# Differential and forgetting attention: probability-times-value matmuls reordered into a high-part pass and a low-part pass with separate waits

A Trainium2 kernel in raw Bass, reviewed for correctness before it was run.

## The reference

~~~python
import jax, jax.numpy as jnp
from jax import lax
import numpy as np
import math
D_MODEL = 1024
BATCH = 1
SEQ = 1024
DEPTH = 1
GRID_W = 64
CTX_LEN = 256
D_MIX = D_MODEL
D_ATTN = D_MIX // 2
D_CONV = D_MIX - D_ATTN
HEAD_DIM = 64
N_HEADS = D_ATTN // HEAD_DIM
WIN_H = 8
WIN_W = 16
CONV_K = 3
ROPE_THETA = 10000.0
RMS_EPS = 1e-6
SPLIT_POINTS = (D_ATTN, 2 * D_ATTN, 3 * D_ATTN, 4 * D_ATTN,
                4 * D_ATTN + D_CONV, 4 * D_ATTN + 2 * D_CONV, 4 * D_ATTN + 3 * D_CONV)
D_IN = 4 * D_ATTN + 4 * D_CONV
def rmsnorm(x, g):
    xf = x.astype(jnp.float32)
    y = xf * lax.rsqrt(jnp.mean(xf * xf, axis=-1, keepdims=True) + RMS_EPS)
    return (y * g.astype(jnp.float32)).astype(x.dtype)
def adaln(cond, w_ada, b_ada):
    m = jax.nn.silu(cond) @ w_ada + b_ada
    return jnp.split(m, 3, axis=-1)
def heads(t):
    return t.reshape(*t.shape[:-1], N_HEADS, HEAD_DIM)
def axial_rope(t, n_cols):
    S = t.shape[1]
    nf = HEAD_DIM // 4
    inv = ROPE_THETA ** (-jnp.arange(nf, dtype=jnp.float32) / nf)
    pos = jnp.arange(S, dtype=jnp.int32)
    row = (pos // n_cols).astype(jnp.float32)
    col = (pos % n_cols).astype(jnp.float32)
    ang = jnp.stack([row[:, None] * inv, col[:, None] * inv], axis=1)
    cos = jnp.cos(ang)[:, None, :, None, :]
    sin = jnp.sin(ang)[:, None, :, None, :]
    tf = t.astype(jnp.float32).reshape(*t.shape[:-1], 2, 2, nf)
    rot = jnp.stack([-tf[..., 1, :], tf[..., 0, :]], axis=-2)
    return (tf * cos + rot * sin).reshape(t.shape).astype(t.dtype)
def neighbourhood_attention(q, k, v, kc, vc, rpb):
    Bn, S, H, Dh = q.shape
    rows = S // GRID_W
    wh = min(WIN_H, rows)
    scale = Dh ** -0.5
    q_plain = q.reshape(Bn, rows, GRID_W, H, Dh)
    q_rot = axial_rope(q, GRID_W).reshape(Bn, rows, GRID_W, H, Dh)
    k_rot = axial_rope(k, GRID_W).reshape(Bn, rows, GRID_W, H, Dh)
    v_g = v.reshape(Bn, rows, GRID_W, H, Dh)
    qi = jnp.arange(rows)
    row_start = jnp.clip(qi - wh // 2, 0, rows - wh)
    row_idx = row_start[:, None] + jnp.arange(wh)[None, :]
    k_rows = k_rot[:, row_idx]
    v_rows = v_g[:, row_idx]
    cols = jnp.arange(GRID_W)
    col_start = jnp.clip(cols - WIN_W // 2, 0, GRID_W - WIN_W)
    col_valid = (cols[None, :] >= col_start[:, None]) & (cols[None, :] < col_start[:, None] + WIN_W)
    dr = row_idx - qi[:, None] + (WIN_H - 1)
    dc = jnp.clip(cols[None, :] - cols[:, None] + (WIN_W - 1), 0, 2 * WIN_W - 2)
    bias = rpb[:, dr[:, None, :, None], dc[None, :, None, :]].astype(jnp.float32)
    s_lat = jnp.einsum('biqhd,birkhd->bhiqrk', q_rot, k_rows,
                       preferred_element_type=jnp.float32) * scale + bias
    s_lat = jnp.where(col_valid[:, None, :], s_lat, -jnp.inf)
    s_ctx = jnp.einsum('biqhd,blhd->bhiql', q_plain, kc,
                       preferred_element_type=jnp.float32) * scale
    n_lat = wh * GRID_W
    s = jnp.concatenate([s_lat.reshape(*s_lat.shape[:4], n_lat), s_ctx], axis=-1)
    p = jax.nn.softmax(s, axis=-1).astype(v.dtype)
    p_lat = p[..., :n_lat].reshape(s_lat.shape)
    p_ctx = p[..., n_lat:]
    o = (jnp.einsum('bhiqrk,birkhd->biqhd', p_lat, v_rows)
         + jnp.einsum('bhiql,blhd->biqhd', p_ctx, vc))
    return o.reshape(Bn, S, H * Dh)
def context_attention(qc, kc, vc):
    Bn, L, H, Dh = qc.shape
    s = jnp.einsum('blhd,bmhd->bhlm', qc, kc, preferred_element_type=jnp.float32) * (Dh ** -0.5)
    p = jax.nn.softmax(s, axis=-1).astype(vc.dtype)
    return jnp.einsum('bhlm,bmhd->blhd', p, vc).reshape(Bn, L, H * Dh)
def centred_short_conv(u, w, b):
    L = u.shape[1]
    pad = CONV_K // 2
    up = jnp.pad(u, ((0, 0), (pad, pad), (0, 0)))
    y = b
    for i in range(CONV_K):
        y = y + up[:, i:i + L] * w[i]
    return y
def gated_short_conv(u, bg, cg, zc, conv_w, conv_b):
    return bg * centred_short_conv(cg * u, conv_w, conv_b) * jax.nn.silu(zc)
def hybrid_layer(x, ctx, c, c_ctx, w_ada, b_ada, norm_g, w_in, q_norm_g, k_norm_g,
                 rpb, conv_w, conv_b, w_out, update_ctx):
    shift, scale, gate = adaln(c, w_ada, b_ada)
    shift_c, scale_c, gate_c = adaln(c_ctx, w_ada, b_ada)
    h = rmsnorm(x, norm_g) * (1 + scale[:, None]) + shift[:, None]
    hc = rmsnorm(ctx, norm_g) * (1 + scale_c) + shift_c
    q, k, v, za, u, bg, cg, zc = jnp.split(h @ w_in, SPLIT_POINTS, axis=-1)
    q = rmsnorm(heads(q), q_norm_g)
    k = rmsnorm(heads(k), k_norm_g)
    if update_ctx:
        qc, kc, vc, zac, uc, bgc, cgc, zcc = jnp.split(hc @ w_in, SPLIT_POINTS, axis=-1)
    else:
        kc, vc = jnp.split(hc @ w_in[:, D_ATTN:3 * D_ATTN], 2, axis=-1)
    kc = rmsnorm(heads(kc), k_norm_g)
    vc = heads(vc)
    attn = neighbourhood_attention(q, k, heads(v), kc, vc, rpb) * jax.nn.silu(za)
    conv = gated_short_conv(u, bg, cg, zc, conv_w, conv_b)
    x_new = x + gate[:, None] * (jnp.concatenate([attn, conv], axis=-1) @ w_out)
    if update_ctx:
        qc = rmsnorm(heads(qc), q_norm_g)
        attn_c = context_attention(qc, kc, vc) * jax.nn.silu(zac)
        conv_c = gated_short_conv(uc, bgc, cgc, zcc, conv_w, conv_b)
        ctx_new = ctx + gate_c * (jnp.concatenate([attn_c, conv_c], axis=-1) @ w_out)
    else:
        ctx_new = ctx
    return x_new, ctx_new
def first_inputs(seed: int = 0) -> dict:
    key = jax.random.key(seed)
    ks = jax.random.split(key, 14)
    f32 = jnp.float32
    x = jax.random.normal(ks[0], (BATCH, SEQ, D_MODEL), f32)
    c = jax.random.normal(ks[1], (BATCH, D_MODEL), f32)
    ctx = jax.random.normal(ks[2], (BATCH, CTX_LEN, D_MODEL), f32)
    c_ctx = jax.random.normal(ks[3], (D_MODEL,), f32)
    w_ada = jax.random.normal(ks[4], (DEPTH, D_MODEL, 3 * D_MODEL), f32) * (0.5 * D_MODEL ** -0.5)
    b_ada = jax.random.normal(ks[5], (DEPTH, 3 * D_MODEL), f32) * 0.01
    norm_g = 1.0 + 0.1 * jax.random.normal(ks[6], (DEPTH, D_MODEL), f32)
    w_in = jax.random.normal(ks[7], (DEPTH, D_MODEL, D_IN), f32) * D_MODEL ** -0.5
    q_norm_g = 1.0 + 0.1 * jax.random.normal(ks[8], (DEPTH, HEAD_DIM), f32)
    k_norm_g = 1.0 + 0.1 * jax.random.normal(ks[9], (DEPTH, HEAD_DIM), f32)
    rpb = 0.1 * jax.random.normal(ks[10], (DEPTH, N_HEADS, 2 * WIN_H - 1, 2 * WIN_W - 1), f32)
    conv_w = jax.random.normal(ks[11], (DEPTH, CONV_K, D_CONV), f32) * CONV_K ** -0.5
    conv_b = 0.01 * jax.random.normal(ks[12], (DEPTH, D_CONV), f32)
    w_out = jax.random.normal(ks[13], (DEPTH, D_MIX, D_MODEL), f32) * D_MIX ** -0.5
    return {"x": x, "c": c, "ctx": ctx, "c_ctx": c_ctx, "w_ada": w_ada, "b_ada": b_ada,
            "norm_g": norm_g, "w_in": w_in, "q_norm_g": q_norm_g, "k_norm_g": k_norm_g,
            "rpb": rpb, "conv_w": conv_w, "conv_b": conv_b, "w_out": w_out}
def first_block(x, c, ctx, c_ctx, w_ada, b_ada, norm_g, w_in, q_norm_g, k_norm_g,
              rpb, conv_w, conv_b, w_out):
    for l in range(DEPTH):
        x, ctx = hybrid_layer(x, ctx, c, c_ctx, w_ada[l], b_ada[l], norm_g[l], w_in[l],
                              q_norm_g[l], k_norm_g[l], rpb[l], conv_w[l], conv_b[l], w_out[l],
                              update_ctx=(l < DEPTH - 1))
    return x
MEM_LEN = 256
N_DIFF_HEADS = 4
DIFF_V_DIM = 2 * HEAD_DIM
N_FOX_HEADS = 8
N_MEM_HEADS = 4
MEM_HEAD_DIM = D_MODEL // N_MEM_HEADS
D_FF = 4 * D_MODEL
N_BUCKETS = 32
MAX_DISTANCE = 128
Q_BLOCK = 128
EPS = 1e-6
DIFF_QK_W = N_DIFF_HEADS * 2 * HEAD_DIM
DIFF_V_W = N_DIFF_HEADS * DIFF_V_DIM
FOX_W = N_FOX_HEADS * HEAD_DIM
IN_SPLITS = [DIFF_QK_W, DIFF_QK_W, DIFF_V_W, FOX_W, FOX_W, FOX_W, N_FOX_HEADS, D_MODEL, D_MODEL]
IN_COLS = int(sum(IN_SPLITS))
IN_OFFSETS = [int(v) for v in np.cumsum(IN_SPLITS)[:-1]]
def _rmsnorm(x, g):
    xf = x.astype(jnp.float32)
    y = xf * lax.rsqrt(jnp.mean(xf * xf, axis=-1, keepdims=True) + EPS)
    return (y * g.astype(jnp.float32)).astype(x.dtype)
def _split_heads(t, n_heads):
    b, s, _ = t.shape
    return t.reshape(b, s, n_heads, -1).transpose(0, 2, 1, 3)
def _merge_blocks(o):
    nb, b, h, qb, d = o.shape
    return o.transpose(1, 0, 3, 2, 4).reshape(b, nb * qb, h, d)
def _t5_bucket(dist):
    dist = jnp.maximum(dist, 0)
    max_exact = N_BUCKETS // 2
    d = jnp.maximum(dist, 1).astype(jnp.float32)
    large = max_exact + (jnp.log(d / max_exact) / math.log(MAX_DISTANCE / max_exact)
                         * (N_BUCKETS - max_exact)).astype(jnp.int32)
    large = jnp.minimum(large, N_BUCKETS - 1)
    return jnp.where(dist < max_exact, dist, large)
def _hybrid_mixer(h, w_in, b_forget, lq1, lk1, lq2, lk2, g_subln, rel_bias,
                  w_diff_out, w_fox_out, w_o, lambda_init):
    b, s, _ = h.shape
    proj = h @ w_in
    qa, ka, va, qb, kb, vb, fl, ga, gb = jnp.split(proj, IN_OFFSETS, axis=-1)
    qa = _split_heads(qa, 2 * N_DIFF_HEADS).reshape(b, N_DIFF_HEADS, 2, s, HEAD_DIM)
    ka = _split_heads(ka, 2 * N_DIFF_HEADS).reshape(b, N_DIFF_HEADS, 2, s, HEAD_DIM)
    qa1, qa2 = qa[:, :, 0], qa[:, :, 1]
    ka1, ka2 = ka[:, :, 0], ka[:, :, 1]
    va = _split_heads(va, N_DIFF_HEADS)
    lam = (jnp.exp(jnp.sum(lq1.astype(jnp.float32) * lk1.astype(jnp.float32)))
           - jnp.exp(jnp.sum(lq2.astype(jnp.float32) * lk2.astype(jnp.float32)))
           + lambda_init)
    qb = _split_heads(qb, N_FOX_HEADS)
    kb = _split_heads(kb, N_FOX_HEADS)
    vb = _split_heads(vb, N_FOX_HEADS)
    log_f = jax.nn.log_sigmoid(fl.astype(jnp.float32) + b_forget.astype(jnp.float32))
    cum = jnp.cumsum(log_f, axis=1).transpose(0, 2, 1)
    scale = HEAD_DIM ** -0.5
    table = rel_bias.astype(jnp.float32)
    k_pos = jnp.arange(s)
    def block(i):
        q0 = i * Q_BLOCK
        q_pos = q0 + jnp.arange(Q_BLOCK)
        dist = q_pos[:, None] - k_pos[None, :]
        causal = dist >= 0
        rel = jnp.transpose(table[_t5_bucket(dist)], (2, 0, 1))
        sl = lambda t: lax.dynamic_slice_in_dim(t, q0, Q_BLOCK, axis=2)
        s1 = jnp.einsum('bhqd,bhkd->bhqk', sl(qa1), ka1).astype(jnp.float32) * scale + rel
        s2 = jnp.einsum('bhqd,bhkd->bhqk', sl(qa2), ka2).astype(jnp.float32) * scale + rel
        a1 = jax.nn.softmax(jnp.where(causal, s1, -jnp.inf), axis=-1)
        a2 = jax.nn.softmax(jnp.where(causal, s2, -jnp.inf), axis=-1)
        oa = jnp.einsum('bhqk,bhkd->bhqd', (a1 - lam * a2).astype(va.dtype), va)
        c_q = lax.dynamic_slice_in_dim(cum, q0, Q_BLOCK, axis=2)
        sb = (jnp.einsum('bhqd,bhkd->bhqk', sl(qb), kb).astype(jnp.float32) * scale
              + (c_q[..., None] - cum[:, :, None, :]))
        pb = jax.nn.softmax(jnp.where(causal, sb, -jnp.inf), axis=-1)
        ob = jnp.einsum('bhqk,bhkd->bhqd', pb.astype(vb.dtype), vb)
        return oa, ob
    oa, ob = lax.map(block, jnp.arange(s // Q_BLOCK))
    ya = _rmsnorm(_merge_blocks(oa), g_subln) * (1.0 - lambda_init)
    ya = ya.reshape(b, s, DIFF_V_W)
    yb = _merge_blocks(ob).reshape(b, s, FOX_W)
    merged = jax.nn.sigmoid(ga) * (ya @ w_diff_out) + jax.nn.sigmoid(gb) * (yb @ w_fox_out)
    return merged @ w_o
def _memory_cross_attention(h, mem_n, w_q, w_kv, w_o):
    b, s, _ = h.shape
    q = _split_heads(h @ w_q, N_MEM_HEADS)
    k, v = jnp.split(mem_n @ w_kv, 2, axis=-1)
    k = _split_heads(k, N_MEM_HEADS)
    v = _split_heads(v, N_MEM_HEADS)
    sc = jnp.einsum('bhqd,bhkd->bhqk', q, k).astype(jnp.float32) * (MEM_HEAD_DIM ** -0.5)
    p = jax.nn.softmax(sc, axis=-1).astype(v.dtype)
    o = jnp.einsum('bhqk,bhkd->bhqd', p, v).transpose(0, 2, 1, 3).reshape(b, s, D_MODEL)
    return o @ w_o
def _sq_relu_mlp(h, w1, w2):
    a = jax.nn.relu(h @ w1)
    return (a * a) @ w2
def second_inputs(seed: int = 0) -> dict:
    key = jax.random.key(seed)
    ks = jax.random.split(key, 24)
    n = lambda k, shape, s: jax.random.normal(k, shape, jnp.float32) * s
    gain = lambda k, shape: 1.0 + 0.02 * jax.random.normal(k, shape, jnp.float32)
    L = DEPTH
    return {
        "x": n(ks[0], (BATCH, SEQ, D_MODEL), 1.0),
        "mem": n(ks[1], (BATCH, MEM_LEN, D_MODEL), 1.0),
        "w_in": n(ks[2], (L, D_MODEL, IN_COLS), D_MODEL ** -0.5),
        "b_forget": 3.0 + n(ks[3], (L, N_FOX_HEADS), 1.0),
        "lambda_q1": n(ks[4], (L, HEAD_DIM), 0.1),
        "lambda_k1": n(ks[5], (L, HEAD_DIM), 0.1),
        "lambda_q2": n(ks[6], (L, HEAD_DIM), 0.1),
        "lambda_k2": n(ks[7], (L, HEAD_DIM), 0.1),
        "g_subln": gain(ks[8], (L, DIFF_V_DIM)),
        "rel_bias": n(ks[9], (N_BUCKETS, N_DIFF_HEADS), 0.5),
        "w_diff_out": n(ks[10], (L, DIFF_V_W, D_MODEL), DIFF_V_W ** -0.5),
        "w_fox_out": n(ks[11], (L, FOX_W, D_MODEL), FOX_W ** -0.5),
        "w_o": n(ks[12], (L, D_MODEL, D_MODEL), D_MODEL ** -0.5),
        "g_mix": gain(ks[13], (L, D_MODEL)),
        "g_mem_q": gain(ks[14], (L, D_MODEL)),
        "g_mem_kv": gain(ks[15], (L, D_MODEL)),
        "w_q_mem": n(ks[16], (L, D_MODEL, D_MODEL), D_MODEL ** -0.5),
        "w_kv_mem": n(ks[17], (L, D_MODEL, 2 * D_MODEL), D_MODEL ** -0.5),
        "w_o_mem": n(ks[18], (L, D_MODEL, D_MODEL), D_MODEL ** -0.5),
        "g_mlp": gain(ks[19], (L, D_MODEL)),
        "w1": n(ks[20], (L, D_MODEL, D_FF), D_MODEL ** -0.5),
        "w2": n(ks[21], (L, D_FF, D_MODEL), D_FF ** -0.5),
        "g_final": gain(ks[22], (D_MODEL,)),
    }
def second_block(x, mem, w_in, b_forget, lambda_q1, lambda_k1, lambda_q2, lambda_k2, g_subln,
              rel_bias, w_diff_out, w_fox_out, w_o, g_mix, g_mem_q, g_mem_kv, w_q_mem,
              w_kv_mem, w_o_mem, g_mlp, w1, w2, g_final):
    for l in range(DEPTH):
        lambda_init = 0.8 - 0.6 * math.exp(-0.3 * l)
        x = x + _hybrid_mixer(_rmsnorm(x, g_mix[l]), w_in[l], b_forget[l], lambda_q1[l],
                              lambda_k1[l], lambda_q2[l], lambda_k2[l], g_subln[l], rel_bias,
                              w_diff_out[l], w_fox_out[l], w_o[l], lambda_init)
        x = x + _memory_cross_attention(_rmsnorm(x, g_mem_q[l]), _rmsnorm(mem, g_mem_kv[l]),
                                        w_q_mem[l], w_kv_mem[l], w_o_mem[l])
        x = x + _sq_relu_mlp(_rmsnorm(x, g_mlp[l]), w1[l], w2[l])
    return _rmsnorm(x, g_final)
def setup_inputs(seed=0):
    out = dict(first_inputs(seed))
    for name, value in second_inputs(seed + 1).items():
        if name != "x":
            out[name + "_2"] = value
    return out
def reference(
    x, c, ctx, c_ctx, w_ada, b_ada, norm_g, w_in, q_norm_g, k_norm_g, rpb, conv_w, conv_b,
    w_out, mem_2, w_in_2, b_forget_2, lambda_q1_2, lambda_k1_2, lambda_q2_2, lambda_k2_2,
    g_subln_2, rel_bias_2, w_diff_out_2, w_fox_out_2, w_o_2, g_mix_2, g_mem_q_2, g_mem_kv_2,
    w_q_mem_2, w_kv_mem_2, w_o_mem_2, g_mlp_2, w1_2, w2_2, g_final_2,
):
    x = first_block(
        x, c, ctx, c_ctx, w_ada, b_ada, norm_g, w_in, q_norm_g, k_norm_g, rpb, conv_w, conv_b,
        w_out,
    )
    return second_block(
        x, mem_2, w_in_2, b_forget_2, lambda_q1_2, lambda_k1_2, lambda_q2_2, lambda_k2_2,
        g_subln_2, rel_bias_2, w_diff_out_2, w_fox_out_2, w_o_2, g_mix_2, g_mem_q_2, g_mem_kv_2,
        w_q_mem_2, w_kv_mem_2, w_o_mem_2, g_mlp_2, w1_2, w2_2, g_final_2,
    )
_drawn_inputs = setup_inputs
def setup_inputs(seed=0):
    import zlib
    import numpy as np
    out = dict(_drawn_inputs(seed))
    spreads = {}
    factors = {'ctx': 3.772,
     'b_ada': 5.406,
     'q_norm_g': 8.0,
     'k_norm_g': 8.0,
     'rpb': 8.0,
     'conv_b': 8.0,
     'lambda_q1_2': 8.0,
     'lambda_k1_2': 3.299,
     'lambda_q2_2': 2.8,
     'g_subln_2': 7.045,
     'g_mix_2': 3.27,
     'g_mem_q_2': 8.0,
     'g_mem_kv_2': 8.0,
     'g_mlp_2': 8.674,
     'g_final_2': 8.732}
    for name, (base, spread) in spreads.items():
        noise = np.random.default_rng([zlib.crc32(name.encode()), seed]).standard_normal(out[name].shape)
        drawn = base * np.exp(spread * noise) if base else spread * noise
        out[name] = __import__('jax').numpy.asarray(drawn.astype(out[name].dtype))
    for name, factor in factors.items():
        out[name] = (out[name] * factor).astype(out[name].dtype)
    return out
~~~

## The kernel before

This version passed the check below.

Parts that the change does not touch are left out, as marked.

~~~python
import math
from contextlib import ExitStack
import numpy as np
import concourse.bass as bass
from concourse import mybir
F = mybir.dt.float32
R = mybir.dt.float32r
ALU = mybir.AluOpType
ACT = mybir.ActivationFunctionType
AX = mybir.AxisListType
P = 128
D = 1024
T = 1024
C = 256
KT = D // P
NT = T // P
CT = C // P
BANK = 512
HD = 64
GRID_W = 64
NEG = -1.0e30
EPS = 1e-6
BIG = 3.0e38
LAMBDA_INIT = 0.8 - 0.6 * math.exp(-0.3 * 0)
T_ATT = 0
T_OUT = T_ATT + 32
T_MIX = T_OUT + 8
T_MERGE = T_MIX + 40
T_WO = T_MERGE + 8
T_MEM = T_WO + 8
T_WOM = T_MEM + 24
T_MLP = T_WOM + 8
N_TILES = T_MLP + 64
FILL = {n: i for i, n in enumerate(
    ["x0", "ctx", "mix", "x1", "y", "merged", "x2", "mem", "memo", "x3"])}
NORM = {n: i for i, n in enumerate(["x0", "ctx", "x1", "mem", "x2", "x3", "final"])}
SCALED = {n: i for i, n in enumerate(["x0", "ctx", "x1", "x2", "mem", "x3"])}
LINEAR = {"out": 0, "wo": 1, "wom": 2}
H_GATE = 4 * 6
H_MQ = H_GATE + 4 * 8
V_NORM, V_MIXG, V_MEMQ, V_MEMKV, V_MLPG, V_FIN, V_BADA = 0, 8, 16, 24, 32, 40, 48
V_QG, V_KG, V_CW, V_CB, V_SUB, V_BF = 72, 73, 74, 86, 90, 91
V_COLS = V_BF + 8
C_ID, C_TRI, C_ONE, C_BD, C_PERM = 0, 128, 256, 384, 512
C_COLS = 640
SEMS = """small_in ada_in0 ada_in1 ada_used ada_rows ada_turned x_in rows_in rope_in fl_in toeplitz
# ... lines 47 to 59 left out
def program(nc, x_t, ctx_t, mem_t, cond_t, small, lam4, consts, rope, masks, rpb_pad, rel_rows,
            w_fl, w_ada, w_stream, y_t):
    ctx = ExitStack()
    with ctx:
        S = {n: ctx.enter_context(nc.semaphore(n)) for n in SEMS}
        def alloc(stack, name, shape, dt=F):
            return stack.enter_context(nc.sbuf_tensor(name, shape, dt))
# ... lines 67 to 87 left out
        ps = ctx.enter_context(nc.psum_tensor("ps", [P, 8 * BANK], F))
# ... lines 89 to 134 left out
        p8_hi = alloc(st4, "p8_hi", [P, NT, 2 * P], R)
        p8_lo = alloc(st4, "p8_lo", [P, NT, 2 * P], R)
        o2 = alloc(st4, "o2", [P, NT, P])
        cumq = alloc(st4, "cumq", [P, NT, 8])
# ... lines 139 to 192 left out
        negc_dram = nc.dram_tensor("negc_dram", [8, T], F).ap()
        band_dram = nc.dram_tensor("band_dram", [8, P, 14, GRID_W], F).ap()
        conv_dram = nc.dram_tensor("conv_dram", [P, 4, T], F).ap()
        strip_dram = nc.dram_tensor("strip_dram", [4, P, T], F).ap()
        gate_dram = nc.dram_tensor("gate_dram", [P, 16, T], F).ap()
        spill = [nc.dram_tensor(f"spill{j}", [P, KT, T], F).ap() for j in range(2)]
        NB = {"x0": (res, T, act_hi, act_lo, acc0b), "ctx": (ctxF, C, hc_hi, hc_lo, accc),
# ... lines 200 to 202 left out
        STAT_BANK = {"x0": 6, "ctx": 5, "x1": 6, "mem": 4, "x2": 6, "x3": 6, "final": 0}
        SQUARES = {"x1": pb, "x2": mo.rearrange("p t c -> p (t c)").rearrange("p (s t) -> p s t", s=2),
                   "x3": sq3}
        Q_TAKEN = {2: 0, 5: 1, 6: 2, 7: 3}
        GAIN = {"x1": V_MIXG, "mem": V_MEMKV, "x2": V_MEMQ, "x3": V_MLPG, "final": V_FIN}
        def gain(name, k):
            if name in ("x0", "ctx"):
                j = 0 if name == "x0" else 1
                return gs[:, k, j:j + 1]
            return vec[:, GAIN[name] + k:GAIN[name] + k + 1]
        def shift(name, k):
            if name in ("x0", "ctx"):
                j = 0 if name == "x0" else 1
                return mod[:, k, j:j + 1]
            return None
        def bank(b, c0=0, c1=BANK):
            return ps[:, b * BANK + c0:b * BANK + c1]
        na_o = ps[:, 6 * BANK - HD:6 * BANK]
        def bcast(src, n):
# ... lines 222 to 228 left out
        HALF_TAKEN = {2: [0], 5: [1], 7: [2], 10: [3], 13: [4], 15: [5]}
        vf = va.rearrange("p t h d -> p t (h d)").rearrange("p t (a h d) -> p t a h d", a=2, h=2)
        nck = [pb[:, a, :] for a in range(2)]
        fo = o2.rearrange("p t d -> p (t d)")
        frb = pb[:, 0, :].rearrange("p (t a d) -> p t a d", a=2, d=HD)
        def fx_o(m):
            return bank(6, 2 * P * (m % 2), 2 * P * (m % 2) + 2 * P)
        FOX_STEPS = [2, 2, 2, 2, 2, 2, 2, 1, 2, 1, 2, 2, 2, 1, 1, 0]
        FOX_GATE = {0: 4, 4: 5, 9: 6, 14: 7}
# ... lines 238 to 271 left out
        def _(pool):
            def split(h, s, free=True, in_turn=False):
                if in_turn:
                    pool.wait_ge(S["w_split"], 2 * h + s)
# ... lines 276 to 283 left out
            def split_range(first, n):
                with pool.Fori(first // 2, (first + n) // 2) as h:
                    split(h, 0)
                    split(h, 1)
            split(0, 0, free=False)
            split(0, 1, free=False)
            pool.wait_ge(S["mask_in"], 16)
            with pool.Fori(0, 4) as i:
# ... lines 292 to 316 left out
            with pool.Fori(0, 4) as i:
# ... lines 318 to 321 left out
                def causal(u):
                    a, qt = divmod(u, NT)
                    if u >= 2:
                        pool.wait_ge(S["fx_logits"], 16 * i + (u - 1))
                    else:
                        pool.wait_ge(S["fx_ck_in"], 32 * i + 32)
                    pool.sem_inc(S["issued"], 1)
# ... lines 329 to 351 left out
        def _(act):
# ... lines 353 to 367 left out
            def norm_hi(name, meanwhile=None):
                r, f = SCALED[name], FILL[name]
                w, hi = NB[name][1:3]
                for k in range(KT):
                    if k == 6 and meanwhile is not None:
                        meanwhile()
                    act.wait_ge(S["scaled"], 8 * r + k + 1)
                    if shift(name, k) is None:
                        nc.scalar.activation(hi[:, k, :], stage[:, k % 2, 0:w], ACT.Copy
                                             ).then_inc(S["hi_ready"], 1)
                    else:
                        nc.scalar.activation(hi[:, k, :], stage[:, k % 2, 0:w], ACT.Identity,
                                             bias=shift(name, k)).then_inc(S["hi_ready"], 1)
            def split_hi(hi, loaded=None, last=None):
                for k in range(KT):
                    if loaded is not None and k == 4:
                        act.wait_ge(loaded, 32)
                    src = last if last is not None and k == KT - 1 else res[:, k, :]
                    nc.scalar.activation(hi[:, k, :], src, ACT.Copy).then_inc(S["hi_ready"], 1)
            act.wait_ge(S["small_in"], 48)
# ... lines 388 to 408 left out
            with act.Fori(0, 4) as i:
# ... lines 410 to 465 left out
                for u in range(16):
                    if u < 15:
                        exp_unit(u + 1)
                    w = 6 * P if window(u % NT)[1] == 512 else 7 * P
                    act.wait_ge(S["na_pt"], 16 * i + (u + 1))
                    if u > 0:
# ... lines 472 to 488 left out
            def residual_loads(name, src, norm, meanwhile=None):
# ... lines 490 to 502 left out
                addend(1, 0)
                if meanwhile is not None:
                    meanwhile()
                with act.Fori(0, 3) as i:
# ... lines 507 to 535 left out
            with act.Fori(0, 4) as i:
# ... lines 537 to 543 left out
                def operands(base):
# ... lines 545 to 560 left out
                    if base == 0:
                        nc.scalar.activation(va[:, :, 0, :], turned.rearrange("p (t d) -> p t d", d=P), ACT.Copy
                                             ).then_inc(S["op_hi"], 1)
                    else:
                        nc.scalar.activation(vf[:, :, :, 0, :], turned.rearrange("p (t a d) -> p t a d", a=2, d=HD),
                                             ACT.Copy).then_inc(S["op_hi"], 1)
                def gate_half(h):
# ... lines 568 to 583 left out
                def low_half(u):
                    act.wait_ge(S["df_pv"], 8 * i + (u + 1))
                    if u > 0:
                        act.wait_ge(S["df_out"], 8 * i + u)
                    nc.scalar.activation(dsh[:, :], fx_o(u)[:, P:2 * P], ACT.Copy,
                                         scale=rinv[:, 2 * (u % 2):2 * (u % 2) + 1]).then_inc(S["df_osh"], 1)
                def mean_square(u):
# ... lines 591 to 596 left out
                for u in range(NT):
# ... lines 598 to 601 left out
                    act.wait_ge(S["df_pt"], 8 * i + (u + 1))
                    nc.scalar.activation(p8_hi[:, 0:u + 1, 0:P],
                                         ps[:, 4 * BANK:4 * BANK + P * (u + 1)].rearrange("p (j q) -> p j q", q=P),
                                         ACT.Copy).then_inc(S["df_pt_hi"], 1)
                    if u > 0:
                        mean_square(u - 1)
# ... lines 608 to 626 left out
                def other_half(m):
                    here, there = (slice(0, HD), slice(HD, P)) if m < 4 else (slice(HD, P), slice(0, HD))
                    act.wait_ge(S["fx_pv"], 8 * i + (m + 1))
                    if m > 0:
                        act.wait_ge(S["fx_out"], 8 * i + m)
                    nc.scalar.activation(osh2[here, :], fx_o(m)[there, :], ACT.Copy).then_inc(S["fx_osh"], 1)
                exp_fox(0)
                for u in range(2 * NT):
# ... lines 635 to 637 left out
                    act.wait_ge(S["fx_pt"], 16 * i + (u + 1))
                    if u >= 2 and u % 2 == 0:
                        act.wait_ge(S["fx_pv"], 8 * i + u // 2)
                    nc.scalar.activation(p8_hi[:, 0:nb, (u % 2) * P:(u % 2 + 1) * P],
                                         ps[:, 4 * BANK:4 * BANK + P * nb].rearrange("p (j q) -> p j q", q=P),
                                         ACT.Copy).then_inc(S["fx_pt_hi"], 1)
                    if u >= 2 and u % 2 == 0:
                        other_half(u // 2 - 1)
                    if u in FOX_GATE:
# ... lines 647 to 653 left out
            def load_gates(s, first, m=0):
                if not first:
                    act.wait_ge(S["lo_ready"], m + (8 * FILL["merged"] + s - 1))
                act.dma_start(gate_g[s][:, :, :], gate_dram[:, bass.ds(2 * m + 2 * s, 2), :]
                              if not first else gate_dram[:, 2 * s:2 * s + 2, :]).then_inc(S[f"tile_in{s}"], 16)
            def sigmoids(s, m):
                act.wait_ge(S[f"tile_in{s}"], 8 * m + 80)
# ... lines 661 to 669 left out
            with act.Fori(0, 3) as i:
                sigmoids(1, 2 * i)
                merged_hi(0, 2 * i)
                load_gates(0, False, 2 * i + 2)
                merged_hi(1, 2 * i)
                load_gates(1, False, 2 * i + 2)
                sigmoids(0, 2 * i + 2)
            sigmoids(1, 6)
# ... lines 678 to 704 left out
            def memory_head(i, ahead):
# ... lines 706 to 723 left out
                for u in range(NT):
# ... lines 725 to 729 left out
                    nc.scalar.activation(mpt_hi[:, u % 2, :], bank(2 + u % 2, 0, C), ACT.Copy
                                         ).then_inc(S["mm_pt_hi"], 1)
                    if ahead and u in Q_TAKEN:
                        h = Q_TAKEN[u]
                        act.wait_ge(S["half_done"], 4 * i + (H_MQ + h + 1))
                        act.wait_ge(S["mm_scores"], 8 * i + (4 if h % 2 == 0 else 8))
                        q_half(h, bank(6 + h % 2), h)
                if ahead:
# ... lines 738 to 743 left out
            with act.Fori(0, 3) as i:
                memory_head(i, True)
            memory_head(3, False)
            act.wait_ge(S["mm_done"], 4)
            split_hi(act_hi)
# ... lines 749 to 775 left out
        def _(dve):
            def note():
                dve.sem_inc(S["issued"], 1)
            def accumulate(name, k, square):
                ac, w, r = NB[name][4], NB[name][1], NORM[name]
                dve.wait_ge(S["sq_ready"], 8 * r + k + 1)
                if k == 0:
                    nc.vector.tensor_copy(ac[:, 0:w], square[:, 0:w]).then_inc(S["acc_done"], 1)
                else:
                    dve.wait_ge(S["acc_done"], 8 * r + k)
                    nc.vector.tensor_tensor(ac[:, 0:w], ac[:, 0:w], square[:, 0:w], ALU.add
# ... lines 787 to 798 left out
            def norm_scale(name):
# ... lines 800 to 802 left out
                def low(k):
                    dve.wait_ge(S["hi_ready"], 8 * f + k + 1)
                    sh = shift(name, k)
                    if sh is None:
                        nc.vector.tensor_tensor(lo[:, k, :], stage[:, k % 2, 0:w], hi[:, k, :].bitcast(F),
                                                ALU.subtract).then_inc(S["lo_ready"], 1)
                    else:
                        nc.vector.scalar_tensor_tensor(out=lo[:, k, :], in0=stage[:, k % 2, 0:w], scalar=sh,
                                                       in1=hi[:, k, :].bitcast(F), op0=ALU.add,
# ... lines 812 to 824 left out
            def split_lo(name, hi, lo, last=None):
                f = FILL[name]
                for k in range(KT):
                    dve.wait_ge(S["hi_ready"], 8 * f + k + 1)
                    src = last if last is not None and k == KT - 1 else res[:, k, :]
                    nc.vector.tensor_tensor(lo[:, k, :], src, hi[:, k, :].bitcast(F), ALU.subtract
                                            ).then_inc(S["lo_ready"], 1)
# ... lines 832 to 863 left out
            with dve.Fori(0, 4) as i:
# ... lines 865 to 918 left out
                def logits(u):
# ... lines 920 to 934 left out
                    note()
                    if row0 is None:
                        band = band_m[a]
                    else:
                        band = band_u[a][:, row0:row0 + 8, :].rearrange("p r c -> p (r c)")
                    nc.vector.tensor_tensor_reduce(out=stage[:, u % 2, 0:nl], in0=ps[:, b0:b0 + nl], in1=band,
# ... lines 941 to 943 left out
                def conv_half(h):
# ... lines 945 to 950 left out
                    elif h < 4:
                        dve.wait_ge(S["cv_step"], 9 * i + 5)
                        nc.vector.tensor_tensor(y_, src, y_, ALU.mult).then_inc(S["cv_step"], 1)
                    else:
                        dve.wait_ge(S["cv_sig"], 2 * i + (h - 3))
                        nc.vector.tensor_tensor(x_, src, x_, ALU.mult).then_inc(S["cv_step"], 1)
                def conv_tap(n):
                    tap = vec[:, bass.ds(V_CW + 4 * n + i, 1)]
                    if n == 1:
# ... lines 960 to 963 left out
                        return
                    dve.wait_ge(S["cv_step"], 9 * i + (3 if n == 0 else 4))
                    x_, y_ = (cv_x[:, 0:T - 1], cv_y[:, 1:T]) if n == 0 else (cv_x[:, 1:T], cv_y[:, 0:T - 1])
                    nc.vector.scalar_tensor_tensor(out=y_, in0=x_, scalar=tap, in1=y_, op0=ALU.mult, op1=ALU.add
                                                   ).then_inc(S["cv_step"], 1)
                TAPS = {5: [1], 6: [0, 2]}
                logits(0)
                logits(1)
                for u in range(16):
                    a, qt = divmod(u, NT)
                    g = 16 * i + u
                    w = 6 * P if window(qt)[1] == 512 else 7 * P
                    dve.wait_ge(S["na_pt_hi"], g + 1)
                    nc.vector.tensor_tensor(pt_lo[:, 0:w], ps[:, 4 * BANK:4 * BANK + w], pt_hi[:, 0:w].bitcast(F),
# ... lines 978 to 998 left out
            def residual(name, T0, gated, norm):
# ... lines 1000 to 1006 left out
                with dve.Fori(0, 4) as i:
                    for s in range(2):
# ... lines 1009 to 1012 left out
                        if gated:
                            gate = mod[:, bass.ds(16 + 2 * i + s, 1), 0:1].rearrange("p a b -> p (a b)")
                            nc.vector.scalar_tensor_tensor(out=out, in0=src, scalar=gate, in1=stage[:, s, :],
                                                           op0=ALU.mult, op1=ALU.add).then_inc(S["lin_evac"], 1)
                        else:
                            nc.vector.tensor_tensor(out, src, stage[:, s, :], ALU.add).then_inc(S["lin_evac"], 1)
                        add_square(s, i)
# ... lines 1020 to 1061 left out
            with dve.Fori(0, 4) as i:
                def low_parts(base):
# ... lines 1064 to 1076 left out
                    if base == 0:
                        nc.vector.tensor_tensor(va[:, :, 1, :], turned.rearrange("p (t d) -> p t d", d=P),
                                                va[:, :, 0, :].bitcast(F), ALU.subtract).then_inc(S["op_lo"], 1)
                    else:
                        nc.vector.tensor_tensor(vf[:, :, :, 1, :], turned.rearrange("p (t a d) -> p t a d", a=2, d=HD),
                                                vf[:, :, :, 0, :].bitcast(F), ALU.subtract).then_inc(S["op_lo"], 1)
                low_parts(0)
                dve.wait_ge(S["strip_in"], 16 * i + 16)
# ... lines 1085 to 1096 left out
                def together(u):
                    dve.wait_ge(S["df_osh"], 8 * i + (u + 1))
                    nc.vector.scalar_tensor_tensor(out=o2[:, u, :], in0=fx_o(u)[:, 0:P],
                                                   scalar=rinv[:, 2 * (u % 2):2 * (u % 2) + 1], in1=dsh[:, :],
                                                   op0=ALU.mult, op1=ALU.add).then_inc(S["df_out"], 1)
                logits(0)
                for u in range(NT):
# ... lines 1104 to 1120 left out
                    if u > 0:
                        together(u - 1)
                    dve.wait_ge(S["df_pt_hi"], g + 1)
                    nc.vector.tensor_tensor(p8_lo[:, 0:u + 1, 0:P],
                                            ps[:, 4 * BANK:4 * BANK + n].rearrange("p (j q) -> p j q", q=P),
                                            p8_hi[:, 0:u + 1, 0:P].bitcast(F), ALU.subtract
                                            ).then_inc(S["df_pt_lo"], 1)
                together(7)
                dve.wait_ge(S["df_ms"], 9 * i + 9)
# ... lines 1130 to 1160 left out
                def evacuate(m):
                    here = slice(0, HD) if m < 4 else slice(HD, P)
                    cols = slice((m % 4) * 2 * P, (m % 4 + 1) * 2 * P)
                    dve.wait_ge(S["fx_osh"], 8 * i + (m + 1))
                    nc.vector.tensor_tensor(fo[here, cols], fx_o(m)[here, :], osh2[here, :], ALU.add
                                            ).then_inc(S["fx_out"], 1)
                fox_logits(0)
# ... lines 1168 to 1173 left out
                for u in range(2 * NT):
                    nb = u % NT + 1
                    x = slice((u % 2) * P, (u % 2 + 1) * P)
                    dve.wait_ge(S["fx_pt_hi"], 16 * i + (u + 1))
                    nc.vector.tensor_tensor(p8_lo[:, 0:nb, x],
                                            ps[:, 4 * BANK:4 * BANK + P * nb].rearrange("p (j q) -> p j q", q=P),
                                            p8_hi[:, 0:nb, x].bitcast(F), ALU.subtract).then_inc(S["fx_pt_lo"], 1)
                    if u + 2 < 2 * NT:
                        fox_logits(u + 2)
                    if u >= 2 and u % 2 == 0:
                        evacuate(u // 2 - 1)
                dve.wait_ge(S["fx_probs"], 16 * i + 16)
# ... lines 1186 to 1217 left out
            norm_sum("mem", mp)
            residual("wo", T_WO, False, "x2")
            norm_rstd("mem")
            norm_rstd("x2")
# ... lines 1222 to 1238 left out
            def memory_head(i, ahead):
# ... lines 1240 to 1255 left out
                for u in range(NT):
# ... lines 1257 to 1267 left out
                    nc.vector.tensor_scalar(out=mo[:, u, :], in0=bank(4 + u % 2, 0, C),
                                            scalar1=rinv[:, u % 2:u % 2 + 1], scalar2=None, op0=ALU.mult
                                            ).then_inc(S["mm_out"], 1)
                    if ahead and u in Q_TAKEN:
                        h = Q_TAKEN[u]
                        q_half_low(h, bank(6 + h % 2), 4 * i + (4 + h + 1))
                if ahead:
                    weight_lo(i, 9)
            with dve.Fori(0, 3) as i:
                memory_head(i, True)
            memory_head(3, False)
            linear_starts("x3")
            split_lo("memo", act_hi, act_lo)
            residual("wom", T_WOM, False, "x3")
            norm_rstd("x3")
            dve.drain().then_inc(S["a_lo"], 2)
            dve.drain().then_inc(S["mlp_acc"], 2)
            norm_scale("x3")
            def hidden(b):
                with dve.Fori(0, 4) as i:
                    for s in range(2):
# ... lines 1289 to 1293 left out
                        nc.vector.tensor_tensor(a_lo[:, bass.ds(2 * i + s, 1), :].rearrange("p o t -> p (o t)"),
                                                stage[:, s, :],
                                                a_hi[:, bass.ds(2 * i + s, 1), :].rearrange("p o t -> p (o t)")
                                                .bitcast(F), ALU.subtract).then_inc(S["a_lo"], 1)
            def outputs(b, last=False):
                with dve.Fori(0, 4) as i:
                    for s in range(2):
# ... lines 1301 to 1325 left out
        def _(pe):
            def mm3(out, wh, wl, xh, xl, start, stop):
                nc.tensor.matmul(out, wh, xh, start=start, stop=False)
                nc.tensor.matmul(out, wh, xl, start=False, stop=False)
                return nc.tensor.matmul(out, wl, xh, start=False, stop=stop)
            def project(s, b0, xh, xl, width, ks=range(KT), ready=None):
                for c in range(0, width, BANK):
                    n = min(BANK, width - c)
                    for k in ks:
                        if ready is not None and c == 0:
                            ready(k)
                        last = mm3(ps[:, b0 * BANK + c:b0 * BANK + c + n], w_hi[:, s, k, :], w_lo[:, s, k, :],
# ... lines 1338 to 1387 left out
            with pe.Fori(0, 4) as i:
# ... lines 1389 to 1409 left out
                def half_turn(n, hi, lo, b0):
                    pe.wait_ge(S["qk_plain_lo"], 2 * i + (n + 1))
                    for c in range(2):
                        nc.tensor.matmul(bank(b0 + c), perm[:, :], hi[:, c * BANK:(c + 1) * BANK],
                                         start=True, stop=False)
                        last = nc.tensor.matmul(bank(b0 + c), perm[:, :], lo[:, c * BANK:(c + 1) * BANK],
                                                start=False, stop=True)
                    last.then_inc(S["qk_perm"], 1)
                head_ss(0, tB, 0)
# ... lines 1419 to 1484 left out
                for u in range(16):
# ... lines 1486 to 1491 left out
                    if u > 0:
                        pe.wait_ge(S["na_out"], g)
                    else:
                        pe.wait_ge(S["cv_u"], i + 1)
                    for j, (c, n) in enumerate(blocks):
# ... lines 1497 to 1504 left out
                    for j, (c, n) in enumerate(blocks):
                        if j < len(lat):
                            vh, vl = v_hi[0:n, key0 // P + j, hv], v_lo[0:n, key0 // P + j, hv]
                        else:
                            vh, vl = vc_hi[:, j - len(lat), hv], vc_lo[:, j - len(lat), hv]
                        last = mm3(na_o, pt_hi[0:n, j * P:(j + 1) * P],
# ... lines 1511 to 1518 left out
            def linear(name, T0, operand):
                L = LINEAR[name]
# ... lines 1521 to 1541 left out
            rows = logf[:, :, :].rearrange("p t h -> p (t h)")
            nc.tensor.matmul(bank(1, 0, 64), tri, rows, start=True, stop=False)
            for d in range(1, NT):
                last = nc.tensor.matmul(bank(1, 8 * d, 64), ones, rows[:, 0:64 - 8 * d], start=False,
                                        stop=(d == NT - 1))
            last.then_inc(S["fl_cum"], 1)
# ... lines 1548 to 1552 left out
            with pe.Fori(0, 4) as i:
# ... lines 1554 to 1574 left out
                        if k == 0:
                            pe.wait_ge(S["gate_copied"], 8 * i + (h + 1))
                        x = slice((h % 2) * BANK, (h % 2 + 1) * BANK)
                        last = mm3(bank(7), w_hi[:, tile % 2, k, :], w_lo[:, tile % 2, k, :], act_hi[:, k, x],
                                   act_lo[:, k, x], k == 0, k == KT - 1)
                        if k == KT - 1:
                            last.then_inc(S["half_done"], 1)
                            if h % 2 == 1:
                                pe.drain().then_inc(S["tile_done"], 1)
                operands(0)
                gate_steps(0, 3)
                def qk(out, a, q, n):
                    for c in range(0, n, BANK):
                        w = min(BANK, n - c)
                        for k in (dkh, dkl):
                            last = nc.tensor.matmul(out[:, c:c + w], qs[:, a, q], k[:, a, c:c + w],
                                                    start=(k is dkh), stop=(k is dkl))
                    return last
                def scores(u):
                    n = P * (u + 1)
                    q = slice(u * P, (u + 1) * P)
                    for m in range(2):
                        if u == 0:
                            pe.wait_ge(S["op_lo"], 6 * i + 2)
                            pe.wait_ge(S["k_dup"], 128 * i + 64)
                        else:
                            pe.wait_ge(S["df_logits"], 16 * i + (2 * u - 1 + m))
                        qk(ps[:, 2 * m * BANK:2 * m * BANK + n], m, q, n).then_inc(S["df_scores"], 1)
                scores(0)
                for u in range(NT):
                    g = 8 * i + u
                    if u + 1 < NT:
                        scores(u + 1)
                    if u > 0:
                        gate_steps(4 * u, 2)
                    pe.wait_ge(S["df_comb"], g + 1)
                    if u > 0:
                        pe.wait_ge(S["df_pt_lo"], g)
                    else:
                        pe.wait_ge(S["op_lo"], 6 * i + 3)
                    for j in range(u + 1):
                        last = nc.tensor.transpose(ps[:, 4 * BANK + j * P:4 * BANK + (j + 1) * P],
                                                   stage[:, u % 2, j * P:(j + 1) * P], ident)
                    last.then_inc(S["df_pt"], 1)
                    gate_steps(4 * u + 2 + (u == 0), 2 - (u == 0))
                    pe.wait_ge(S["df_pt_lo"], g + 1)
                    if u > 0:
                        pe.wait_ge(S["df_out"], 8 * i + u)
                    for j in range(u + 1):
                        nc.tensor.matmul(fx_o(u), p8_hi[:, j, 0:P], va[:, j, :, :].rearrange("p h d -> p (h d)"),
                                         start=(j == 0), stop=False)
                        last = nc.tensor.matmul(fx_o(u)[:, 0:P], p8_lo[:, j, 0:P], va[:, j, 0, :], start=False,
                                                stop=(j == u))
                    last.then_inc(S["df_pv"], 1)
                operands(5)
                gate_steps(32, 4)
                def fox_scores(u):
                    a, qt = divmod(u, NT)
                    n = P * (qt + 1)
                    b0 = 2 * (u % 2) * BANK
                    if u == 0:
                        pe.wait_ge(S["op_lo"], 6 * i + 5)
                        pe.wait_ge(S["k_dup"], 128 * i + 128)
                    if u >= 2:
                        pe.wait_ge(S["fx_logits"], 16 * i + (u - 1))
                    qk(ps[:, b0:b0 + n], a, slice(qt * P, (qt + 1) * P), n).then_inc(S["fx_scores"], 1)
                fox_scores(0)
                fox_scores(1)
                pe.wait_ge(S["df_normed"], i + 1)
                pe.wait_ge(S["op_lo"], 6 * i + 6)
                for t in range(NT):
                    last = nc.tensor.transpose(ps[:, 4 * BANK + t * P:4 * BANK + (t + 1) * P], o2[:, t, :], ident)
                last.then_inc(S["df_ot"], 1)
                gate_steps(36, 2)
                done = 38
                for u in range(2 * NT):
                    a, qt = divmod(u, NT)
                    g = 16 * i + u
                    pe.wait_ge(S["fx_probs"], g + 1)
                    if u > 0:
                        pe.wait_ge(S["fx_pt_lo"], g)
                    else:
                        pe.wait_ge(S["df_done"], i + 2)
                    for j in range(qt + 1):
                        last = nc.tensor.transpose(ps[:, 4 * BANK + j * P:4 * BANK + (j + 1) * P],
                                                   stage[:, u % 2, j * P:(j + 1) * P], ident)
                    last.then_inc(S["fx_pt"], 1)
                    if u + 2 < 2 * NT:
                        fox_scores(u + 2)
                    gate_steps(done, FOX_STEPS[u])
                    done += FOX_STEPS[u]
                    if u % 2 == 1:
                        m = u // 2
                        pe.wait_ge(S["fx_pt_lo"], g + 1)
                        if m >= 2:
                            pe.wait_ge(S["fx_out"], 8 * i + (m - 1))
                        for j in range(qt + 1):
                            c0 = 0 if j < qt else P
                            v = vf[:, j, a, :, :].rearrange("p h d -> p (h d)")
                            nc.tensor.matmul(fx_o(m)[:, c0:2 * P], v, p8_hi[:, j, c0:2 * P], start=(j == 0), stop=False)
                            last = nc.tensor.matmul(fx_o(m)[:, c0:2 * P], v, p8_lo[:, j, c0:2 * P], start=False,
                                                    stop=(j == qt))
                        last.then_inc(S["fx_pv"], 1)
                pe.wait_ge(S["fx_tail"], 3 * i + 3)
                for t in range(NT):
                    last = nc.tensor.transpose(ps[:, 4 * BANK + t * P:4 * BANK + (t + 1) * P],
                                               pb[:, 0, t * P:(t + 1) * P], ident)
                last.then_inc(S["fx_ot"], 1)
            with pe.Fori(0, 4) as i:
                for s in range(2):
                    tile_ready(2 * i + (T_MERGE + s))
                    pe.wait_ge(S["mg_step"], 6 * i + (3 * s + 2))
                    project(s, 4 * s, y_hi, y_lo, T, range(0, 4), filled("y"))
                    project(s, 4 * s + 2, y_hi, y_lo, T, range(4, 8), filled("y")).then_inc(S["tile_done"], 1)
            pe.wait_ge(S["lo_ready"], 8 * FILL["merged"] + 7)
            linear("wo", T_WO, "merged")
            sum_squares("mem")
            sum_squares("x2")
            spread("mem")
            spread("x2")
            for c in range(2):
                tile_ready(T_MEM + c)
                project(c, 2 * c, act_hi, act_lo, T, ready=filled("x2")).then_inc(S["tile_done"], 1)
            pe.wait_ge(S["lo_ready"], 8 * FILL["mem"] + 8)
            pe.wait_ge(S["mm_out"], 1)
            def memory_head(i, ahead):
                t0 = 6 * i + T_MEM
                for c in range(2):
                    tile_ready(t0 + 2 + c)
                    project(c, 4 + c, m_hi, m_lo, C).then_inc(S["tile_done"], 1)
                pe.wait_ge(S["mq_split_lo"], 4 * i + 4)
                for c in range(2):
                    tile_ready(t0 + 4 + c)
                    for k in range(KT):
                        last = mm3(bank(6, c * C, (c + 1) * C), w_hi[:, c, k, :], w_lo[:, c, k, :], m_hi[:, k, :],
                                   m_lo[:, k, :], k == 0, k == KT - 1)
                    last.then_inc(S["tile_done"], 1)
                pe.wait_ge(S["v_raw"], i + 13)
                for t in range(CT):
                    for c in range(2):
                        last = nc.tensor.transpose(bank(7, t * C + c * P, t * C + (c + 1) * P),
                                                   mo[:, c, t * P:(t + 1) * P], ident)
                last.then_inc(S["v_turned"], 1)
                def q_steps(first, n_steps):
                    for step in range(first, first + n_steps):
                        c, h, k = step // 16, step // 8, step % 8
                        if k == 0:
# ... lines 1722 to 1773 left out
            with pe.Fori(0, 3) as i:
                memory_head(i, True)
            memory_head(3, False)
            linear("wom", T_WOM, "memo")
            sum_squares("x3")
# ... lines 1779 to 1815 left out
def _rope():
# ... lines 1817 to 1820 left out
    for p in range(P):
        ax, f = (p % HD) // 32, p % 16
        coord = (pos // GRID_W if ax == 0 else pos % GRID_W).astype(np.float32)
        ang = (coord * inv[f]).astype(np.float32)
        out[p, 0], out[p, 1] = np.cos(ang), np.sin(ang)
    return out
def _masks():
# ... lines 1828 to 1832 left out
    for a in range(2):
        for r in range(9):
            row_ok = r <= 7 if a == 0 else 1 <= r <= 8
            out[a * 64:(a + 1) * 64, r] = col if row_ok else NEG
        out[a * 64:(a + 1) * 64, 9] = col
    return out
# ... lines 1839 to 1850 left out
_OUT = "out_0_dram"
def kernel(**inputs):
# ... lines 1853 to 1878 left out
    small = np.concatenate(
        [_cols(a["norm_g"][0]), _cols(a["g_mix_2"][0]), _cols(a["g_mem_q_2"][0]), _cols(a["g_mem_kv_2"][0]),
         _cols(a["g_mlp_2"][0]), _cols(a["g_final_2"]), _cols(a["b_ada"][0]),
         np.tile(a["q_norm_g"][0], 2)[:, None], np.tile(a["k_norm_g"][0], 2)[:, None],
         _cols(a["conv_w"][0].reshape(-1)), _cols(a["conv_b"][0]), a["g_subln_2"][0][:, None],
         np.tile(a["b_forget_2"][0][None], (P, 1))], 1)
# ... lines 1885 to 1887 left out
    ins = dict(x_t=x_t, ctx_t=ctx_t, mem_t=mem_t, cond_t=cond_t, small=small, lam4=lam4,
               consts=_constants(), rope=_rope(), masks=_masks(),
               rpb_pad=_place_rpb(a["rpb"][0]), rel_rows=_place_rel(a["rel_bias_2"]), w_fl=w_fl,
               w_ada=_tiles(a["w_ada"][0], BANK), w_stream=w_stream)
    nc = bacc.Bacc("TRN2", target_bir_lowering=False, num_devices=1)
    arrays, aps = {}, {}
    for name, v in ins.items():
        v = np.ascontiguousarray(v)
        arrays[f"in_{name}_dram"] = v
        aps[name] = nc.dram_tensor(f"in_{name}_dram", v.shape, mybir.dt.from_np(v.dtype),
                                   kind="ExternalInput").ap()
    y_t = nc.dram_tensor(_OUT, (P, KT, T), F, kind="ExternalOutput").ap()
# ... lines 1900 to 1904 left out
~~~

## The change

In both attention loops the tensor engine multiplies transposed probabilities, split into `p8_hi` (made by ScalarE) and `p8_lo` (made by VectorE), by the split values. The change runs all `p8_hi` products as soon as the high part is ready, waiting on `df_pt_hi` or `fx_pt_hi`. It then waits on `df_pt_lo` or `fx_pt_lo` only before the `p8_lo` products. The VectorE subtraction that makes the low part should thereby overlap with useful matmuls, while the accumulated sum stays the same apart from its order.

~~~diff
--- before.py
+++ after.py
@@ -1616,14 +1616,16 @@
                         last = nc.tensor.transpose(ps[:, 4 * BANK + j * P:4 * BANK + (j + 1) * P],
                                                    stage[:, u % 2, j * P:(j + 1) * P], ident)
                     last.then_inc(S["df_pt"], 1)
                     gate_steps(4 * u + 2 + (u == 0), 2 - (u == 0))
-                    pe.wait_ge(S["df_pt_lo"], g + 1)
+                    pe.wait_ge(S["df_pt_hi"], g + 1)
                     if u > 0:
                         pe.wait_ge(S["df_out"], 8 * i + u)
                     for j in range(u + 1):
                         nc.tensor.matmul(fx_o(u), p8_hi[:, j, 0:P], va[:, j, :, :].rearrange("p h d -> p (h d)"),
                                          start=(j == 0), stop=False)
+                    pe.wait_ge(S["df_pt_lo"], g + 1)
+                    for j in range(u + 1):
                         last = nc.tensor.matmul(fx_o(u)[:, 0:P], p8_lo[:, j, 0:P], va[:, j, 0, :], start=False,
                                                 stop=(j == u))
                     last.then_inc(S["df_pv"], 1)
                 operands(5)
@@ -1664,17 +1666,20 @@
                     gate_steps(done, FOX_STEPS[u])
                     done += FOX_STEPS[u]
                     if u % 2 == 1:
                         m = u // 2
-                        pe.wait_ge(S["fx_pt_lo"], g + 1)
+                        pe.wait_ge(S["fx_pt_hi"], g + 1)
                         if m >= 2:
                             pe.wait_ge(S["fx_out"], 8 * i + (m - 1))
-                        for j in range(qt + 1):
-                            c0 = 0 if j < qt else P
-                            v = vf[:, j, a, :, :].rearrange("p h d -> p (h d)")
-                            nc.tensor.matmul(fx_o(m)[:, c0:2 * P], v, p8_hi[:, j, c0:2 * P], start=(j == 0), stop=False)
-                            last = nc.tensor.matmul(fx_o(m)[:, c0:2 * P], v, p8_lo[:, j, c0:2 * P], start=False,
-                                                    stop=(j == qt))
+                        for p8 in (p8_hi, p8_lo):
+                            if p8 is p8_lo:
+                                pe.wait_ge(S["fx_pt_lo"], g + 1)
+                            for j in range(qt + 1):
+                                c0 = 0 if j < qt else P
+                                last = nc.tensor.matmul(fx_o(m)[:, c0:2 * P],
+                                                        vf[:, j, a, :, :].rearrange("p h d -> p (h d)"),
+                                                        p8[:, j, c0:2 * P], start=(j == 0 and p8 is p8_hi),
+                                                        stop=(j == qt and p8 is p8_lo))
                         last.then_inc(S["fx_pv"], 1)
                 pe.wait_ge(S["fx_tail"], 3 * i + 3)
                 for t in range(NT):
                     last = nc.tensor.transpose(ps[:, 4 * BANK + t * P:4 * BANK + (t + 1) * P],
~~~

## The check

The check is the build for the chip, then a run in the instruction-level simulator with its race detector on. The run must end, and the outputs must be finite and agree with the reference within bounds. The ways it can end:

A. it passes
B. a data race: two accesses to the same memory (SBUF, PSUM or DRAM) that nothing orders, a PSUM bank conflict among them
C. a semaphore race: a wait that different increments can meet, or an increment or clear that is not ordered with a wait and can change what the wait sees
D. deadlock or hang: instructions wait on each other for ever, whether the build finds the cycle, the simulator stops, or the run times out
E. NaN or inf turns up in an output or on the way
F. wrong values: finite, but they differ from the reference by more than the check allows
G. a read of memory that was never written or still holds another tile's data, or an access out of bounds
H. the build refuses the kernel: no space, an operand or instruction that the hardware rules do not allow, or a check of the builder such as low-precision accumulation
I. the chip stops the program with an error

## The review, before the run

**Counts.** ScalarE increments `df_pt_hi` once per `u`, eight per trip, and the new wait is `g + 1 = 8i + u + 1`. It increments `fx_pt_hi` once per `u`, sixteen per trip, and the wait is `16i + u + 1`. Both match. For odd `u` the latter covers both column halves of `p8_hi`. The low waits keep their old values, and each high increment precedes its low one, so no new wait cycle appears.

**Accumulation.** `start` is set only on the high `j == 0` matmul and `stop` only on the last low one. In the fox loop `qt` is odd, so `j == 0` always covers columns 0 to 2P. The last block still uses `c0 = P`, so stale columns of block `qt` are not read. The low differential pass adds onto `[0:P]`, already written by the high pass. Only the summation order changes.

**Operands.** `va` is complete by `op_lo >= 6i+3`, and `vf` by `op_lo >= 6i+6`; both waits come earlier on the tensor engine. ScalarE overwrites `p8_hi` in the differential loop only after the next `df_pt`, which follows these matmuls in PE order. In the fox loop it waits on `fx_pv` at even `u`. `p8_lo` follows the high copy. All safe.

**Bank 6, differential loop.** `fx_o(u)` alternates halves of one bank. `pe.wait_ge(S["df_out"], 8 * i + u)` still precedes the high pass, so `together(u-1)` has finished reading. `together` itself waits on `df_osh`, so ScalarE's `low_half` read is finished too. At `u == 0` the wait on `fx_done` in `operands(0)` covers the previous trip's last evacuation. VectorE's concurrent low subtraction reads banks 4 and 5, not 6. Safe.

**Bank 6, fox loop.** This deserves the least trust. `fx_o(m)` and `fx_o(m-1)` are the two halves of bank 6. The explicit wait is `fx_out >= 8i + (m - 1)`, which proves `evacuate(m-2)` finished but says nothing about `evacuate(m-1)`. For `m = 1` there is no `fx_out` wait at all.

The old code was ordered by the wait now moved. VectorE at `u = 2m` does `p8_lo(2m)`, `fox_logits(2m+2)`, `evacuate(m-1)`, and only at `u = 2m+1` increments `fx_pt_lo` to `16i + 2m + 2`. The old PE wait for that value therefore implied that `evacuate(m-1)` was done.

The new wait is for `fx_pt_hi`, from ScalarE. Take `m = 1`, `u = 3`, `i = 0`:
- PE waits `fx_probs >= 4` and `fx_pt_lo >= 3`. The latter is the low part of `u = 2`, issued before `evacuate(0)`.
- `fox_scores(5)` waits `fx_logits >= 4`, which is also earlier.
- ScalarE's high copy for `u = 3` needs `fx_pt`. Even if an exp of `u = 4` precedes it, that needs only `fox_logits(4)`, which VectorE issues before `evacuate(0)`.
- `other_half(0)` is earlier in ScalarE order, so ScalarE's own read is covered.

Nothing visible orders VectorE's read of `fx_o(0)` in `evacuate(0)` before the high matmul into `fx_o(1)`. The same holds for `m = 2..7`, on every trip.

The columns are disjoint, but the bank and quadrants are shared. The Trainium skill's PSUM page states that a tensor-engine write and a VectorE read of one bank and quadrant collide even at disjoint columns. It also says the `start` matmul clears written bits over the whole bank. The evacuation will often finish first because ScalarE has an exp and a copy to run, but that is timing, not order. A detector working by ordering at bank level should report it; one working by byte overlap or simulated time might not. Waiting for `fx_out >= 8i + m` from `m >= 1` would close it.

**Build, bounds, NaN.** No new shapes, dtypes or allocations.

Chances: A 31%, B 62%, C 1%, D 1%, E 1%, F 2%, G 1%, H 0.5%, I 0.5%.

Forecast: B.

## The result

The version failed with a data race.

~~~text
PsumBankConflict: PSUM bank conflict (core 0): PE WRITE(ps) and the earlier DVE READ(ps) both use PSUM bank 6, partitions 0-31, and nothing orders them: the earlier instruction is DVE instruction #727 and engine PE is only synchronized with DVE instructions through #726. Two engines may not access one 2048-byte PSUM bank within the same 32-partition quadrant at the same time, reads included and whether or not their bytes overlap (here partitions 0-63 on DVE and 0-127 on PE): the bank is one single-ported RAM per partition and the hardware does not arbitrate. On trn2 the NEFF runs to completion and NRT reports TRAINIUM_NC_ERROR_TYPE_PSUM_COLLISION (NRT_EXEC_COMPLETED_WITH_ERR, code 1004), a colliding read can return corrupted data and a colliding Activation or DVE write is mostly dropped; measured for every pairing of a PE write, an Activation read or write and a DVE read or write in one block, clean across quadrants and across banks. Order the two with a semaphore wait, or put them on different banks. (neuron-cc's scheduler fences such pairs, in a pass concourse does not run; Tile serializes the accesses to each PSUM bank.)
Prior Instruction I-3207 : DVE TensorTensor wait:S[fx_osh]>=R[DVE_tmp_2956] out=[dt.float32@o2_set:[[1024, 64], [1, 256]]] in=[dt.float32@ps_set+3072:[[4096, 64], [1, 256]], dt.float32@osh2_set:[[256, 64], [1, 256]]] op=AluOpType.add  update:S[fx_out]++1
Current Instruction I-6517 :  PE Matmult wait:S[fx_pt_hi]>=R[PE_tmp_5924] out=[dt.float32@ps_set+3328:[[4096, 128], [1, 256]]] in=[dt.float32r@p8_hi_set:[[2048, 128], [1, 256]], dt.float32r@va_set:[[2048, 128], [1, 128]]] start_tensor_calc=True stop_tensor_calc=False tile_size=(128, 128) tile_position=(0, 0) 
~~~

## The repair

A later version passed the same check. Against the failing version:

~~~diff
--- before.py
+++ after.py
@@ -1662,20 +1662,20 @@
                                                    stage[:, u % 2, j * P:(j + 1) * P], ident)
                     last.then_inc(S["fx_pt"], 1)
                     if u + 2 < 2 * NT:
                         fox_scores(u + 2)
                     gate_steps(done, FOX_STEPS[u])
                     done += FOX_STEPS[u]
                     if u % 2 == 1:
                         m = u // 2
                         pe.wait_ge(S["fx_pt_hi"], g + 1)
-                        if m >= 2:
-                            pe.wait_ge(S["fx_out"], 8 * i + (m - 1))
+                        if m >= 1:
+                            pe.wait_ge(S["fx_out"], 8 * i + m)
                         for p8 in (p8_hi, p8_lo):
                             if p8 is p8_lo:
                                 pe.wait_ge(S["fx_pt_lo"], g + 1)
                             for j in range(qt + 1):
                                 c0 = 0 if j < qt else P
                                 last = nc.tensor.matmul(fx_o(m)[:, c0:2 * P],
                                                         vf[:, j, a, :, :].rearrange("p h d -> p (h d)"),
                                                         p8[:, j, c0:2 * P], start=(j == 0 and p8 is p8_hi),
                                                         stop=(j == qt and p8 is p8_lo))
~~~

## Why

**The fault.** `fx_o(m)` returns the two halves of bank 6 in turn, through `2 * P * (m % 2)`. Consecutive fox groups therefore share one 2 KiB bank on all partitions. Before the tensor engine writes group `m`, VectorE must have finished `evacuate(m-1)`, which reads the other half.

**How the passing version ordered it.** For `m >= 1`, at `u = 2m` VectorE runs the `p8_lo` subtraction, then `fox_logits(u + 2)` where `u + 2 < 2 * NT`, then `evacuate(u // 2 - 1)`, which is `evacuate(m-1)`. At `u = 2m + 1` it runs the next `p8_lo` subtraction, which raises `fx_pt_lo` to `16i + 2m + 2`. The tensor engine waited for that value, so the evacuation was finished when the wait passed. The explicit wait `fx_out >= 8 * i + (m - 1)` reaches no further than `evacuate(m-2)` and is absent for `m < 2`. The needed edge was carried by a wait that names a different product.

**What the change did.** The wait before the first `fx_o(m)` matmul became `pe.wait_ge(S["fx_pt_hi"], g + 1)`, a ScalarE increment. The `fx_pt_lo` wait moved below the whole high pass. The `fx_out` line stayed one group short.

**Reading the message.**
- The matmul writes at `ps_set+3328`, which is 6·512 + 256, the second half of bank 6. It has `start_tensor_calc=True`, so it is the `j == 0` high matmul of an odd `m`.
- The VectorE instruction reads from `ps_set+3072` on 64 partitions and writes `o2_set` with no printed offset. In `evacuate`, `cols` starts at `(m % 4) * 2 * P` and partitions 0–63 mean `m < 4`, so this is `evacuate(0)`.
- The `va_set` operand has no offset either, so `a` is 0 and `m` is 1 or 3. `evacuate(0)` is the immediately preceding group for `m = 1`, that is `u = 3`, which has no `fx_out` wait; at `m = 3` the wait `fx_out >= 8i + 2` already covers `evacuate(0)`.

The tool says that PE is synchronized through VectorE #726 and that the read is #727. In code order the step just before `evacuate(0)` is `fox_logits(4)`. The likely path to #726 is ScalarE's next exponential ahead of its high copy, but those ScalarE lines are left out, so this is an inference.

**The repair.** `if m >= 1` with `pe.wait_ge(S["fx_out"], 8 * i + m)` removes the fault. `evacuate` increments `fx_out` once per group, eight times per trip by the `8 * i` in the waits (the call for group 7 is in lines left out), so `8i + m` means `evacuate(m-1)` of this trip has completed. This is a true ordering edge and not a way of silencing the check. It also covers `m = 2..7`, where the old target was one short. No run above shows those groups failing, since the run reports only this pair.

In the printed code the repaired wait closes no cycle. For `m < 7`, `evacuate(m-1)` comes after `fox_logits(2m+2)`, whose scores the tensor engine issues earlier, at `u = 2m`. It also needs `fx_osh`, which follows `fx_pv` of group `m-1`.

The low subtraction at `u = 2m + 1` can still overlap the high pass. The repair touches only these two lines. The differential hunk and the split into two passes stayed as they were and passed, so neither had to be undone.

The message does not name the outer trip that raised it.

## On a chip

Yes, it could do harm when the two accesses overlap in time: the Trainium skill's PSUM page says a TensorE write and a VectorE read in one bank and quadrant raise a collision error even at disjoint columns, and that the colliding read mostly returns wrong data. The tool message likewise says that such a pair collides whether or not the bytes overlap and that the read can return corrupted data, with the program running to its end under code 1004. How often the overlap would occur in this kernel is not shown.

## The review in hindsight

The review was right in letter, place and remedy. The deciding step was to list VectorE's order at `u = 2m` and see that "The old PE wait for that value therefore implied that `evacuate(m-1)` was done", and then to test the new ScalarE wait for the same implication. Its worked case, `m = 1` and `u = 3`, is the pair the tool named, apart from the outer trip, which the message does not show. Its remark that ScalarE's path reaches only `fox_logits(4)` fits the message's #726.

Its proposed wait, `fx_out >= 8i + m` from `m >= 1`, is exactly the repair. One remaining doubt, that a detector "working by byte overlap or simulated time might not" report it, was about the checker and not about the code.

## What to carry to other kernels

When a wait is replaced by one on an earlier event or another engine, list everything the old wait implied through the in-order queue of the engine that signalled it, not only the product its name suggests. Here a wait on the low part also proved that an evacuation placed before it had finished.
For PSUM buffers that alternate within one bank and share its quadrants, treat the halves as a single resource: the write of group `m` needs the reads of group `m-1` finished, not only those of `m-2`. Check that the wait's count reaches that group, the first groups included.
